# A change to a kernel

A Trainium2 kernel in raw Bass. Each change is traced through the code before it is run; then its result is given, and at the end why.

## The inputs

From the reference program:

~~~python
D_MODEL = 1024
BATCH = 1
SEQ = 512
DEPTH = 2
EPS = 1e-6
RWKV_HEADS = 8
RWKV_HEAD_DIM = 64
RWKV_DIM = RWKV_HEADS * RWKV_HEAD_DIM
DECAY_LORA = 64
AAA_LORA = 64
GATE_LORA = 160
RWKV_IN = 3 * RWKV_DIM + DECAY_LORA + AAA_LORA + GATE_LORA
GN_EPS = 64e-5
MLA_HEADS = 4
MLA_NOPE = 64
MLA_ROPE = 32
MLA_QK = MLA_NOPE + MLA_ROPE
MLA_V = 64
MLA_DIM = MLA_HEADS * MLA_V
Q_LORA = 192
KV_LORA = 128
MLA_IN = Q_LORA + KV_LORA + MLA_ROPE
ROPE_THETA = 10000.0
Q_BLOCK = 128
GMLP_GROUPS = 4
GMLP_GROUP_DIM = 64
GMLP_DIM = GMLP_GROUPS * GMLP_GROUP_DIM
CHUNK = 128
GMLP_IN = 2 * GMLP_DIM
N_IN = RWKV_IN + MLA_IN + GMLP_IN
D_MIX = RWKV_DIM + MLA_DIM + GMLP_DIM
MEM_TOKENS = 256
MEM_HEADS = 4
MEM_HEAD_DIM = 64
MEM_DIM = MEM_HEADS * MEM_HEAD_DIM
N_GROUPS = 4
EXPERTS_PER_GROUP = 8
N_EXPERTS = N_GROUPS * EXPERTS_PER_GROUP
TOP_K = 2
D_EXPERT = 512
MOE_BLOCK = 128
kernel_name = 'hybrid_rwkv7_mla_gmlp_memxattn_hmoe'
~~~

The reference program's inputs, by name, type and shape:

~~~text
x: float32 [1, 512, 1024]
mem: float32 [1, 256, 1024]
positions: int32 [1, 512]
norm_mix_g: float32 [2, 1024]
w_in: float32 [2, 1024, 2688]
shift_mu: float32 [2, 1824]
rwkv_w0: float32 [2, 512]
rwkv_w_up: float32 [2, 64, 512]
rwkv_a0: float32 [2, 512]
rwkv_a_up: float32 [2, 64, 512]
rwkv_g_up: float32 [2, 160, 512]
rwkv_k_k: float32 [2, 512]
rwkv_k_a: float32 [2, 512]
rwkv_r_k: float32 [2, 8, 64]
rwkv_ln_g: float32 [2, 512]
rwkv_ln_b: float32 [2, 512]
mla_q_norm_g: float32 [2, 192]
mla_w_uq: float32 [2, 192, 384]
mla_kv_norm_g: float32 [2, 128]
mla_w_ukv: float32 [2, 128, 512]
mla_q_g: float32 [2, 96]
mla_k_g: float32 [2, 96]
gmlp_v_norm_g: float32 [2, 256]
gmlp_ws: float32 [2, 4, 128, 128]
gmlp_b: float32 [2, 4, 128]
w_out: float32 [2, 1024, 1024]
mem_norm_g: float32 [1024]
mem_w_kv: float32 [1024, 512]
mem_k_g: float32 [64]
norm_mem_g: float32 [2, 1024]
mem_w_q: float32 [2, 1024, 256]
mem_q_g: float32 [2, 64]
mem_w_o: float32 [2, 256, 1024]
norm_ffn_g: float32 [2, 1024]
moe_w_group: float32 [2, 1024, 4]
moe_b_group: float32 [2, 4]
moe_w_expert: float32 [2, 1024, 32]
moe_b_expert: float32 [2, 32]
moe_w1: float32 [2, 32, 1024, 512]
moe_w3: float32 [2, 32, 1024, 512]
moe_w2: float32 [2, 32, 512, 1024]
~~~

## The kernel

This version passes the check below. Parts that the changes do not touch are left out, as marked.

~~~python
import numpy as np
import concourse.bass as bass
from concourse import mybir
from contextlib import ExitStack
F32 = mybir.dt.float32
I32 = mybir.dt.int32
ALU = mybir.AluOpType
ACT = mybir.ActivationFunctionType
AX = mybir.AxisListType.X
P = 128
DEPTH, SEQ, D = 2, 512, 1024
NT = SEQ // P
# ... lines 13 to 18 left out
NG, NE, EPG = 4, 32, 8
DE = 512
HM = DE // P
CAP = 64
# ... lines 23 to 44 left out
        self.sem, self.n = sem, 0
# ... lines 46 to 51 left out
def build(nc, xT_d, memT_d, pos_d, inv_d, colp_d, memcol_d, w_in_d, lora_d, gup_d, gup2_d, wuq_d, wukv_d, wsT_d,
          gb_d, w_out_d, wkv_d, wm_d, wr_d, br_d, we_d, out_d):
    ctx = ExitStack()
    with ctx:
        ys_d = nc.dram_tensor("expert_rows", (NE * CAP + CAP, D), F32, kind="Internal").ap()
        def sb(name, shape, dt=F32):
            return ctx.enter_context(nc.sbuf_tensor(name, shape, dt))
        stage = []
        held = [ExitStack()]
        def sem(name):
            stage.append(held[0].enter_context(nc.semaphore(name)))
            return stage[-1]
# ... lines 64 to 86 left out
        B = [ctx.enter_context(nc.psum_tensor(f"bank{i}", [P, 512], F32)) for i in range(8)]
# ... lines 88 to 90 left out
        arena = sb("arena", [P, 10880])
        ident = sb("ident", [P, P])
        ones_mean = sb("ones_mean", [P, P])
        ones = sb("ones", [P, P])
# ... lines 95 to 97 left out
        before = sb("before", [P, P])
# ... lines 99 to 106 left out
        slot_iota = sb("slot_iota", [P, SEQ])
        slot0 = sb("slot0", [P, NE])
        row_base = sb("row_base", [P, NE + 2])
# ... lines 110 to 144 left out
        def keep_busy(bank, n, w):
            for _ in range(n):
                nc.tensor.matmul(bank[:, 0:w], ident[:, :], mask4[:, 0:w // P, :], start=True, stop=True)
# ... lines 148 to 189 left out
        def heads_summed(bank, src):
            for c in range(RC):
                for i in range(NT):
                    last = nc.tensor.matmul(bank[32 * i:32 * i + 32, 0:P], head_pick[:, c, :],
                                            src[:, c, i * P:(i + 1) * P], start=c == 0, stop=c == RC - 1)
            return last
        def heads_given(bank, c, src):
            return nc.tensor.matmul(bank[:, :], head_give[:, c, :], src, start=True, stop=True)
# ... lines 198 to 212 left out
        def scale_first(eng, lay):
# ... lines 214 to 216 left out
            eng.tensor_tensor(w, w, colp[:, COLS["g_mix"]:COLS["g_mix"] + KD].unsqueeze(2).to_broadcast([P, KD, P]),
# ... lines 218 to 224 left out
        def token_means(eng, i, bank, done, means):
            eng.wait_ge(done, i + 1)
            for k in range(KD):
                last = nc.tensor.matmul(bank[:, 0:P], ones_mean[:, :], sqx[i % 2][:, k, :], start=k == 0,
                                        stop=k == KD - 1)
            last.then_inc(means, 1)
        def token_root(eng, i, bank, means):
            eng.wait_ge(means, i + 1)
            eng.activation(rsx[:, i * P:(i + 1) * P], bank[:, 0:P], ACT.Sqrt,
# ... lines 234 to 307 left out
        with nc.Block() as block:
# ... lines 309 to 321 left out
            def _(eng):
# ... lines 323 to 330 left out
                fill(ones[:, :], 1.0)
# ... lines 332 to 337 left out
                eng.sem_inc(s_gc, 1)
# ... lines 339 to 343 left out
                eng.sem_inc(s_gc, 1)
                fill(before[:, :], 1.0)
                keep(before[:, :], [[1, P]], 0, -1, ALU.is_gt, 0.0)
# ... lines 347 to 378 left out
                g(eng.iota(slot_iota[:, :], pattern=[[1, SEQ]], base=0, channel_multiplier=0,
                           allow_small_or_imprecise_dtypes=True))
                g(eng.iota(slot0[:, :], pattern=[[CAP, NE]], base=0, channel_multiplier=0,
                           allow_small_or_imprecise_dtypes=True))
                for half in range(2):
                    rows = slice(CAP * half, CAP * half + CAP)
                    g(eng.iota(row_base[rows, 0:NE + 1], pattern=[[2 * CAP, NE + 1]], base=half, channel_multiplier=2,
                               allow_small_or_imprecise_dtypes=True))
                    g(eng.iota(row_base[rows, NE + 1:NE + 2], pattern=[[0, 1]], base=0, channel_multiplier=1,
# ... lines 388 to 390 left out
            def _(eng):
# ... lines 392 to 403 left out
                v(eng.tensor_tensor(ang.rearrange("p (i j) -> p i j", i=NT),
                                    pf.unsqueeze(2).to_broadcast([P, NT, HALF]),
                                    small[:, 0:HALF].unsqueeze(1).to_broadcast([P, NT, HALF]), ALU.mult))
# ... lines 407 to 419 left out
                eng.sem_inc(s_done, 1)
# ... lines 421 to 500 left out
        for layer in range(DEPTH):
# ... lines 502 to 547 left out
            with nc.Block() as block:
                @block.sync
                def _(eng):
# ... lines 551 to 562 left out
                    if not layer:
                        eng.wait_ge(s_bl, 1)
                        eng.dma_start(ys_d.rearrange("r (h n) -> (r h) n", h=2).rearrange("(a p) n -> p a n", p=P),
                                      blank.unsqueeze(1).to_broadcast([P, 2 * (NE * CAP + CAP) // P, 512])
# ... lines 567 to 569 left out
                def _(eng):
# ... lines 571 to 573 left out
                    if layer:
                        combine_gather(eng, ys_d[0:NE * CAP, :])
# ... lines 576 to 582 left out
                    eng.sem_inc(s_hg, 1)
# ... lines 584 to 586 left out
                def _(eng):
# ... lines 588 to 625 left out
                    eng.sem_inc(s_b5, 1)
# ... lines 627 to 659 left out
                    eng.sem_inc(s_b8, 1)
# ... lines 661 to 667 left out
                def _(eng):
# ... lines 669 to 714 left out
                    v(eng.tensor_tensor(chunks(X5), chunks(X5),
                                        small[:, 0:16].unsqueeze(2).to_broadcast([P, 16, P]), ALU.subtract))
# ... lines 717 to 758 left out
                def _(eng):
# ... lines 760 to 788 left out
                    if layer:
                        keep_busy(B[7], 10, 4 * P)
# ... lines 791 to 881 left out
            def start_block(eng, step, s):
                for R in HALVES:
                    step(eng.tensor_tensor(even(XLc[R, RH * s:RH * s + RH, :]), even(big[s][R, :, 0, R]),
                                           pair[R, :].unsqueeze(1).to_broadcast([64, RH, 32]), ALU.mult))
                x = even(XLc[:, RH * s:RH * s + RH, :])
                return eng.tensor_tensor(x, x, even1(eye[:, :]).unsqueeze(1).to_broadcast([P, RH, 32]), ALU.add)
# ... lines 888 to 891 left out
            with nc.Block() as block:
                @block.tensor
                def _(eng):
# ... lines 895 to 909 left out
                    for n0 in (0, 2):
# ... lines 911 to 938 left out
                        for s in range(2):
                            n = n0 + s
                            tok = slice(n * P, (n + 1) * P)
                            for q, src in enumerate((vT, BT, kT)):
# ... lines 943 to 949 left out
                                if i > 3 * n0:
                                    keep_busy(B[6], 1, P)
                        keep_busy(B[6], 1, 2 * P)
# ... lines 953 to 1055 left out
                def _(eng):
# ... lines 1057 to 1059 left out
                    for n0 in (0, 2):
                        if n0:
                            eng.wait_ge(s_xa, 22)
                        for R in HALVES:
                            g(eng.tensor_copy(XLc[R, :, :].rearrange("p h (a two) -> p h a two", two=2)[:, :, :, 1],
                                              eye[R, :].rearrange("p (a two) -> p a two", two=2)[:, :, 1]
                                              .unsqueeze(1).to_broadcast([64, 2 * RH, 32])))
# ... lines 1067 to 1069 left out
                        if n0 == 0:
                            g(eng.memset(XU[0][64:128, :, 0:64], 0.0))
                            g(eng.memset(XU[1][64:128, :, 0:64], 0.0))
                            eng.sem_inc(s_xz, 1)
# ... lines 1074 to 1122 left out
                def _(eng):
                    v = vch.on(eng)
                    k = 0
                    for n0 in (0, 2):
# ... lines 1127 to 1154 left out
                        for L in range(5):
                            for q in range(4):
                                k += 1
                                eng.wait_ge(s_t1, k)
                                eng.tensor_tensor(quarter(T1c, q), four(B[q][:, 0:P]),
                                                  lvl[:, L, :].unsqueeze(1).to_broadcast([P, 4, 32]),
# ... lines 1161 to 1185 left out
                        for s in range(2):
# ... lines 1187 to 1208 left out
                            if n == 2:
# ... lines 1210 to 1213 left out
                                eng.tensor_tensor(f, f, g_rs.unsqueeze(2).to_broadcast([P, 16, RN]), ALU.mult)
                            eng.wait_ge(s_st, n + 1)
                            v(eng.tensor_tensor(Stmp, bu, Stmp, ALU.add))
                            for e in range(2):
                                rows = slice(64 * e, 64 * e + 64)
                                last = eng.tensor_tensor(STb[(n + 1) % 2][rows, :, 64 * e:64 * e + 64], Stmp[rows],
                                                         fexp[rows, :, n:n + 1].to_broadcast([64, RC, RN]), ALU.mult)
                            last.then_inc(s_stc, 1)
                            if n < NT - 2:
                                v(eng.tensor_tensor(ST[:, :, :], Stmp,
                                                    fexp[:, :, n:n + 1].to_broadcast([P, RC, RN]), ALU.mult))
# ... lines 1225 to 1311 left out
            with nc.Block() as block:
# ... lines 1313 to 1326 left out
                def _(eng):
                    eng.memset(gn_rs, 0.0).then_inc(s_gz, 1)
                    eng.wait_ge(s_gw, 16)
                    eng.tensor_tensor(wsm, wsm, mask4[:, 2:3, :].to_broadcast([P, 4, P]),
# ... lines 1331 to 1337 left out
                def _(eng):
# ... lines 1339 to 1352 left out
                    def flip_qk(src, h, bank):
                        for i in range(NT):
                            last = nc.tensor.transpose(bank[0:QK, i * P:(i + 1) * P], src[:, i, h, :], ident[:, :])
# ... lines 1356 to 1430 left out
                def _(eng):
# ... lines 1432 to 1447 left out
                    def flipped_out(z, bank):
                        eng.wait_ge(s_qt, z + 1)
                        dst = (qT if z < 4 else kTm)[0:QK, z % 4, :]
                        eng.activation(dst, bank[0:QK, :], ACT.Copy,
# ... lines 1452 to 1504 left out
                def _(eng):
                    v = vch.on(eng)
                    cos_b = cosT[:, :, :].unsqueeze(2).to_broadcast([P, NT, HEADS, HALF])
                    sin_b = sinT[:, :, :].unsqueeze(2).to_broadcast([P, NT, HEADS, HALF])
                    def gn_scale(c):
# ... lines 1510 to 1512 left out
                        eng.sem_inc(s_gx, 1)
# ... lines 1514 to 1523 left out
                    def mix_out(c):
                        eng.wait_ge(s_sp, c + 1)
                        eng.wait_ge(s_gb, 64)
                        eng.scalar_tensor_tensor(out=hT[:, 6 + c, :].rearrange("p (n t) -> p n t", t=P),
                                                 in0=b_mix[c][:, :].rearrange("p (n t) -> p n t", t=P),
                                                 scalar=col("gv_g", c),
                                                 in1=gbb[:, c:c + 1, :].to_broadcast([P, NT, P]),
                                                 op0=ALU.mult, op1=ALU.add).then_inc(s_gm2, 1)
                    eng.tensor_copy(k_sb[:, :, :, NOPE:QK], kr[:, :, :].unsqueeze(2).to_broadcast(
# ... lines 1533 to 1545 left out
                    eng.sem_inc(s_r2, 1)
# ... lines 1547 to 1551 left out
                    eng.tensor_tensor(f, f, qk_rs[:, 0:16].unsqueeze(2).to_broadcast([P, 16, QK]),
# ... lines 1553 to 1557 left out
                    v(eng.tensor_tensor(k_rs, k_rs, kr_sum.unsqueeze(2).to_broadcast([P, NT, HEADS]), ALU.add))
                    eng.sem_inc(s_r2, 1)
# ... lines 1560 to 1562 left out
                    eng.tensor_tensor(f, f, qk_rs[:, 16:32].unsqueeze(2).to_broadcast([P, 16, QK]),
# ... lines 1564 to 1666 left out
            def exp_x(eng, h, i0, i1):
                if i0 == 0:
# ... lines 1669 to 1671 left out
                for i in range(i0, i1):
# ... lines 1673 to 1695 left out
                eng.tensor_scalar(qx[:, c, :], B[4 + c][:, :], col("xq_g"), SCX, ALU.mult, ALU.mult).then_inc(s_q4, 1)
            def query_root(eng, c):
                eng.wait_ge(s_q2, c + 1)
                eng.activation(xf[:, :, 2 * c:2 * c + 2], x_var[:, :, 2 * c:2 * c + 2], ACT.Sqrt,
                               bias=epsc[:, 5:6]).then_inc(s_q3, 1)
            def query_factors(eng, c):
                f = xf[:, :, 2 * c:2 * c + 2]
                eng.wait_ge(s_q3, c + 1)
                eng.reciprocal(f, f).then_inc(s_q5, 1)
                eng.wait_ge(s_q5, c + 1)
            def norm_x(eng, v, h):
                eng.wait_ge(s_xe, 4 * (h + 1))
                v(eng.reciprocal(smx[:, 4 * h:4 * h + 4], smx[:, 4 * h:4 * h + 4]))
                eng.tensor_tensor(Px[h % 2], Px[h % 2],
                                  smx[:, 4 * h:4 * h + 4].unsqueeze(2).to_broadcast([P, NT, MEM]),
                                  ALU.mult).then_inc(s_xn, 1)
            htok = arena[:, 0:4096].rearrange("p (i n) -> p i n", i=NT)
            GE = 4
            GS = GE * CAP
            selg = [arena[:, 4096 + 1024 * z:5120 + 1024 * z].rearrange("p (i s) -> p i s", i=NT) for z in range(2)]
            xgg = [hT[:, 4 * z:4 * z + 4, :].rearrange("p c t -> p (c t)").rearrange("p (k s) -> p k s", k=KD)
                   for z in range(2)]
            hr = [arena[:, 6144 + 512 * u:6656 + 512 * u] for u in range(2)]
            sg = [arena[:, 7168 + 256 * u:7424 + 256 * u].rearrange("p (m s) -> p m s", m=HM) for u in range(2)]
            hid = [arena[:, 7680 + 256 * u:7936 + 256 * u].rearrange("p (m s) -> p m s", m=HM) for u in range(2)]
            ysb = [arena[:, 8192 + 512 * u:8704 + 512 * u] for u in range(2)]
            sel0 = arena[:, 4096:4352].rearrange("p (i s) -> p i s", i=NT)
            xr0 = arena[:, 9216:9728]
            lgT = arena[0:36, 9216:9728]
            xg0, spread = hT[:, 0, :], hT[:, 1, :]
            lg = arena[:, 9728:9872].rearrange("p (i n) -> p i n", i=NT)
            em, oh1, oh2, M, tmp = [arena[:, 9872 + 128 * z:10000 + 128 * z].rearrange("p (i n) -> p i n", i=NT)
                                    for z in range(5)]
            rankm = arena[:, 10512:10656].rearrange("p (e i) -> p e i", i=NT)
            rank = arena[:, 10656:10784].rearrange("p (i n) -> p i n", i=NT)
            gmax, gsum, m1, m2, ratio, _g1, _g2, idx, slot = [small[:, 4 * z:4 * z + 4] for z in range(9)]
            eg, goh, gt = [small[:, 64 + 16 * z:80 + 16 * z].rearrange("p (i n) -> p i n", i=NT) for z in range(3)]
            gates = em
            inside, extra, row33 = gmax, m1, m2
            cntf = small[:, 128:160]
            MORE = 2 * SEQ // CAP
            more_e, more_b, more_n = smalli[0:1, 16:16 + MORE], smalli[0:1, 32:32 + MORE], smalli[0:1, 48:49]
            more_x, more_cum, more_c = cntf[0:1, :], small[0:1, 160:192], small[0:1, 224:256]
            more_f, more_s = small[0:1, 192:192 + MORE], small[0:1, 208:208 + MORE]
# ... lines 1740 to 1746 stand in the diff
            s_sg, s_hd, s_dn, s_ys = sem("silu_done"), sem("hidden_ready"), sem("down_done"), sem("rows_ready")
            s_ml, s_ra = sem("overflow_list"), sem("row_tables")
            row_past = arena[:, 10784:10784 + NE]
            rows_done = 16 * (NE // 2) * layer
            def bc(ap, n):
                return ap.unsqueeze(2).to_broadcast([P, NT, n])
            def row(ap, n):
                return ap.unsqueeze(1).to_broadcast([P, NT, n])
            b_turn = (B[4], B[5], B[0], B[3])
            def flip_h(eng, z):
                if z >= 4:
                    eng.wait_ge(s_htc, z - 3)
                for k in range(4):
                    kk = 4 * (z % 2) + k
                    last = nc.tensor.transpose(b_turn[z % 4][:, k * P:(k + 1) * P],
                                               xT[:, kk, (z // 2) * P:(z // 2 + 1) * P], ident[:, :])
                last.then_inc(s_ht, 1)
            def pe_gather0():
                for i in range(NT):
                    for half in range(2):
                        last = nc.tensor.matmul(B[0][CAP * half:CAP * half + CAP, :], sel0[:, i, :],
                                                htok[:, i, 512 * half:512 * half + 512], start=i == 0,
                                                stop=i == NT - 1)
                return last
            def pe_flip(bank, src):
                for j in range(4):
                    last = nc.tensor.transpose(bank[:, j * P:(j + 1) * P], src[:, j * P:(j + 1) * P], ident[:, :])
                return last
            def pe_up0():
                for k in range(KD):
                    o = (k % 4) * P + (k // 4) * CAP
                    for j in range(2):
# ... lines 1779 to 1787 stand in the diff
            def pe_up_half(u, x, half, bank):
                for k in range(4 * half, 4 * half + 4):
                    for j in range(2):
                        last = nc.tensor.matmul(bank[CAP * j:CAP * j + CAP, :], x[:, k, :], up_w(u, j, k),
                                                start=k == 0, stop=k == KD - 1)
                return last
            def pe_down(u, bank, slot):
                for m in range(HM):
                    for half in range(2):
                        last = nc.tensor.matmul(bank[CAP * half:CAP * half + CAP, :], hid[u][:, m, :],
                                                down_w(slot, m, half), start=m == 0, stop=m == HM - 1)
                return last
            def up_half(bank, half):
                return bank[:, :].rearrange("p (m a s) -> p m a s", m=HM, a=2)[:, :, half, :]
            def store_rows(eng, u, e):
                eng.indirect_dma_start(out=ys_d.rearrange("r (h n) -> (r h) n", h=2),
# ... lines 1804 to 1813 stand in the diff
            def with_gain(eng, z, part, bank, n):
                gain = colp[:, COLS["g_ffn"] + 2 * part:COLS["g_ffn"] + 2 * part + 2]
                return eng.tensor_tensor(xgg[z][:, 2 * part:2 * part + 2, 0:n],
                                         bank[:, :].rearrange("p (k s) -> p k s", k=2)[:, :, 0:n],
                                         gain.unsqueeze(2).to_broadcast([P, 2, n]), ALU.mult)
            with nc.Block() as block:
                @block.sync
                def _(eng):
                    for j in range(3):
                        load_unit(eng, 0, j, 0, s_e[j])
                    eng.wait_ge(s_o, KD)
                    for j in range(2):
                        load_unit(eng, 1, j, 1, s_e[3 + j])
                    eng.wait_ge(s_o, 2 * KD)
                    load_unit(eng, 1, 2, 1, s_e[5])
                    def turn(g, u, ups, downs, start=None, last=False, up_e=None, down_e=None):
                        z, x = u % 2, 1 - u % 2
                        up_e = GE * g + (u + 3) if up_e is None else up_e
                        down_e = GE * g + (u + 2) if down_e is None else down_e
                        if ups:
                            if start is None or start > 1:
                                eng.wait_ge(s_ua, GE * g + (u + 2))
                                load_unit(eng, x, 0, up_e, s_e[3 * x])
                            eng.wait_ge(s_mu, GE * g + (u + 2))
                            load_unit(eng, x, 1, up_e, s_e[3 * x + 1])
                            if start == 0:
                                eng.wait_ge(s_ua, 3)
                                load_unit(eng, 0, 0, 4, s_e[0])
                        if downs:
                            eng.wait_ge(s_dn, GE * g + (u + 1))
                            load_unit(eng, z, 2, down_e, s_e[3 * z + 2])
                        if last and u == GE - 2 and layer < DEPTH - 1:
                            eng.wait_ge(s_ua, NE)
                            load_w_in(eng, slice(layer + 1, layer + 2), (3,))
                    eng.wait_ge(s_ua, 1)
                    load_unit(eng, 0, 0, 2, s_e[0])
                    eng.wait_ge(s_ua, 2)
                    load_unit(eng, 1, 0, 3, s_e[3])
                    eng.wait_ge(s_mu, 1)
                    load_unit(eng, 0, 1, 2, s_e[1])
                    for u in range(GE):
                        turn(0, u, True, True, u)
                    with eng.Fori(1, GROUPS - 1) as g:
                        for u in range(GE):
                            turn(g, u, True, True)
# ... lines 1859 to 1872 left out
                def _(eng):
                    eng.wait_ge(s_wm, 16)
                    eng.tensor_tensor(wmq, wmq, colp[:, COLS["g_mem"]:COLS["g_mem"] + KD].unsqueeze(2)
                                      .to_broadcast([P, KD, 2 * P]), ALU.mult).then_inc(s_wq, 1)
                    eng.tensor_tensor(wr[:, :, :], wr[:, :, :], colp[:, COLS["g_ffn"]:COLS["g_ffn"] + KD].unsqueeze(2)
                                      .to_broadcast([P, KD, NG + NE]), ALU.mult).then_inc(s_wq, 1)
                    eng.wait_ge(s_ra, 2)
                    for n in range(NE + 1 if FINAL else NE):
                        eng.wait_ge(s_ys, n + 3)
                        store_rows(eng, n % 2, n)
                @block.tensor
                def _(eng):
# ... lines 1885 to 1893 left out
                    eng.wait_ge(s_wq, 1)
                    query(eng, 0, 0, KD).then_inc(s_q0, 1)
                    query(eng, 1, 0, 3)
                    query_sums(eng, 0)
                    scores_x(eng, 0)
                    query(eng, 1, 3, KD).then_inc(s_q0, 1)
                    keep_busy(B[6], 3, P)
                    query_sums(eng, 1)
                    flip_x(eng, 0)
                    scores_x(eng, 1)
                    flip_x(eng, 1)
                    keep_busy(B[6], 4, P)
                    pv_x(eng, 0)
                    keep_busy(B[7], 6, P)
                    flip_x(eng, 2)
                    keep_busy(B[7], 4, P)
                    flip_x(eng, 3)
                    keep_busy(B[7], 4, P)
                    pv_x(eng, 1)
                    keep_busy(B[4], 2, P)
                    eng.wait_ge(s_xo, 2)
                    eng.wait_ge(s_wq, 2)
                    for c in range(KD + 2):
                        if c < KD:
                            if c >= 4:
                                eng.wait_ge(s_or, KD + c - 3)
                            for k in range(2):
                                last = nc.tensor.matmul(B[c % 4][:, :], wmo[:, k, c * P:(c + 1) * P], oX[:, k, :],
                                                        start=k == 0, stop=k == 1)
                            last.then_inc(s_o, 1)
                        if c >= 2:
                            eng.wait_ge(s_or, KD + c - 1)
                            last = nc.tensor.matmul(B[6][0:36, :], wr[:, c - 2, :], xT[:, c - 2, :], start=c == 2,
                                                    stop=c == KD + 1)
                    last.then_inc(s_lt, 1)
                    norm_mean(eng, nrm_acc)
                    flip_h(eng, 0)
                    eng.wait_ge(s_ltc, 1)
                    eng.wait_ge(s_rt, NT + 1)
                    for i in range(NT):
                        last = nc.tensor.transpose(B[7][:, i * 36:(i + 1) * 36], lgT[:, i * P:(i + 1) * P],
                                                   ident[0:36, 0:36])
                    last.then_inc(s_lg, 1)
                    for z in range(1, 2 * NT):
# ... lines 1938 to 1952 stand in the diff
                            last = pe_gather_k(z, k, b_gather[part % 2], n)
                        last.then_inc(s_g, 1)
                    def up(g, z, u, half):
                        w = u % 2
                        eng.wait_ge(s_e[3 * w + half], 32 * g + 16 * (u // 2 + 1))
                        pe_up_half(w, xgg[z][:, :, CAP * u:CAP * u + CAP], half, b_up[w]).then_inc(
                            (s_ua, s_mu)[half], 1)
                    def flip(g, u):
                        eng.wait_ge(s_hr, GE * g + (u + 1))
                        pe_flip(b_flip[u % 2], hr[u % 2]).then_inc(s_th, 1)
                    def gather(g, z, u, n=GS):
                        if u == 0:
                            eng.wait_ge(s_sel, g + 2)
                        eng.wait_ge(s_tk, GE * g + (u + 3))
                        gather_part(1 - z, u, n)
                    def down(g, u):
                        w = u % 2
                        eng.wait_ge(s_e[3 * w + 2], 32 * g + 16 * (u // 2 + 1))
                        eng.wait_ge(s_ys, GE * g + (u + 1))
                        eng.wait_ge(s_hd, GE * g + (u + 1))
                        pe_down(w, b_down[w], w).then_inc(s_dn, 1)
                    def turn(g, z, u, more, ahead, n=GS):
                        last = u == GE - 1
                        if ahead:
                            if last:
                                eng.wait_ge(s_tk, GE * g + (GE + 2))
                            up(*((g + 1, 1 - z, 0) if last else (g, z, u + 1)), 0)
                        if more and last:
                            gather(g, z, u, n)
                        flip(g, u)
                        if ahead:
                            if last:
                                eng.wait_ge(s_tk, GE * g + 2 * GE)
                            up(*((g + 1, 1 - z, 0) if last else (g, z, u + 1)), 1)
# ... lines 1987 to 1996 stand in the diff
                    gather_part(0, 2)
                    gather_part(0, 3)
                    eng.wait_ge(s_tk, 4)
                    up(0, 0, 0, 1)
                    up(0, 0, 1, 1)
                    flip(0, 0)
                    up(0, 0, 2, 0)
                    down(0, 0)
                    gather(0, 0, 0)
                    flip(0, 1)
                    up(0, 0, 2, 1)
                    gather(0, 0, 1)
                    down(0, 1)
                    for u in range(2, GE):
                        turn(0, 0, u, True, True)
                    for u in range(GE):
                        turn(1, 1, u, True, True)
                    with eng.Fori(1, GROUPS // 2 - 1) as gg:
                        for z in range(2):
                            for u in range(GE):
                                turn(2 * gg + z, z, u, True, True)
                    for z in range(2):
                        for u in range(GE):
                            turn(GROUPS - 2 + z, z, u, FINAL or z == 0, FINAL or z == 0 or u < GE - 1,
                                 CAP if z else GS)
                    if FINAL:
                        turn(GROUPS, 0, 0, False, False)
                @block.scalar
                def _(eng):
                    norm_squares(eng, 1, nrm_sq, 0, None, ACT.Sqrt)
                    eng.wait_ge(s_q0, 1)
                    eng.activation(qx_sq[:, 0, :], B[4][:, :], ACT.Square).then_inc(s_q1, 1)
                    query_root(eng, 0)
                    exp_x(eng, 0, 0, 4)
                    exp_x(eng, 1, 0, 2)
                    eng.wait_ge(s_q0, 2)
                    eng.activation(qx_sq[:, 1, :], B[5][:, :], ACT.Square).then_inc(s_q1, 1)
                    exp_x(eng, 1, 2, 4)
                    query_root(eng, 1)
                    eng.activation(small[:, 628:629], epsc[:, 2:3], ACT.Exp)
                    copy_x(eng, 0)
                    copy_x(eng, 1)
                    exp_x(eng, 2, 0, 4)
                    exp_x(eng, 3, 0, 4)
# ... lines 2041 to 2049 left out
                    for z in range(2 * NT):
                        eng.wait_ge(s_ht, z + 1)
                        eng.activation(htok[:, z // 2, 512 * (z % 2):512 * (z % 2) + 512], b_turn[z % 4][:, :],
                                       ACT.Copy, scale=rs4[:, z // 2:z // 2 + 1]).then_inc(s_htc, 1)
                    eng.wait_ge(s_gd, 1)
                    eng.activation(eg, eg, ACT.Exp).then_inc(s_ge2, 1)
# ... lines 2056 to 2077 left out
                def _(eng):
                    v = vch.on(eng)
                    def add_out(first):
                        for c in range(KD):
                            eng.wait_ge(s_o, first + c + 1)
                            eng.tensor_tensor(xT[:, c, :], xT[:, c, :], B[c % 4][:, :], ALU.add).then_inc(s_or, 1)
                            if c:
                                norm_add(eng, 1 + first // KD, c - 1, nrm_sq, nrm_acc)
                        norm_add(eng, 1 + first // KD, KD - 1, nrm_sq, nrm_acc)
                    add_out(0)
                    query_out(eng, 0)
                    query_factors(eng, 0)
                    max_x(eng, v, 0)
                    max_x(eng, v, 1)
                    norm_x(eng, v, 0)
                    query_out(eng, 1)
                    query_factors(eng, 1)
                    norm_x(eng, v, 1)
                    max_x(eng, v, 2)
                    max_x(eng, v, 3)
                    norm_x(eng, v, 2)
                    norm_x(eng, v, 3)
                    add_out(KD)
                    norm_factors(eng)
                    eng.wait_ge(s_lg, 1)
                    eng.wait_ge(s_rr, NT + 1)
                    v(eng.tensor_tensor(lg, B[7][:, 0:144].rearrange("p (i n) -> p i n", i=NT), bc(rs4, 36), ALU.mult))
                    v(eng.tensor_tensor(lg, lg, row(brb[:, :], 36), ALU.add))
                    def first_max(src, n, best, out, t):
                        v(eng.tensor_reduce(best, src, AX, ALU.max))
                        v(eng.tensor_tensor(out, src, bc(best, n), ALU.is_ge))
                        v(eng.scalar_tensor_tensor(out=t, in0=out, scalar=-1000.0, in1=row(slot_iota[:, 0:n], n),
                                                   op0=ALU.mult, op1=ALU.add))
                        v(eng.tensor_reduce(idx, t, AX, ALU.min))
                        v(eng.tensor_tensor(out, t, bc(idx, n), ALU.is_equal))
                    first_max(lg[:, :, 0:NG], NG, gmax, goh, gt)
                    v(eng.tensor_tensor(eg, lg[:, :, 0:NG], bc(gmax, NG), ALU.subtract))
                    eng.sem_inc(s_gd, 1)
                    v(eng.tensor_scalar(gt, goh, BIG, -BIG, ALU.mult, ALU.add))
                    v(eng.tensor_tensor(em.rearrange("p i (g n) -> p i g n", g=NG),
                                        lg[:, :, NG:NG + NE].rearrange("p i (g n) -> p i g n", g=NG),
                                        gt.unsqueeze(3).to_broadcast([P, NT, NG, EPG]), ALU.add))
                    first_max(em, NE, m1, oh1, tmp)
                    v(eng.scalar_tensor_tensor(out=em, in0=oh1, scalar=-2 * BIG, in1=em, op0=ALU.mult, op1=ALU.add))
                    first_max(em, NE, m2, oh2, tmp)
                    v(eng.tensor_tensor(M, oh1, oh2, ALU.add))
# ... lines 2124 to 2151 stand in the diff
                    v(eng.tensor_tensor(tmp, oh2, bc(gate2, NE), ALU.mult))
                    v(eng.tensor_tensor(gates, gates, tmp, ALU.add))
                    v(eng.memset(more_x, 0.0))
                    for b in range(1, SEQ // CAP):
                        v(eng.scalar_tensor_tensor(out=more_x, in0=more_c, scalar=float(b * CAP), in1=more_x,
                                                   op0=ALU.is_gt, op1=ALU.add))
                    v(eng.tensor_tensor_scan(more_cum, scan_keep[0:1, 1:1 + NE], more_x, 0.0, ALU.mult, ALU.add))
                    v(eng.tensor_copy(more_n, more_cum[:, NE - 1:NE]))
                    v(eng.tensor_tensor(more_t, slot_iota[0:1, 0:MORE].unsqueeze(2).to_broadcast([1, MORE, NE]),
                                        more_cum.unsqueeze(1).to_broadcast([1, MORE, NE]), ALU.is_ge))
                    v(eng.tensor_reduce(more_f, more_t, AX, ALU.add))
                    v(eng.tensor_scalar(more_f, more_f, float(NE - 1), None, ALU.min))
                    v(eng.tensor_copy(more_e, more_f))
                    v(eng.tensor_tensor(more_t, more_t, more_x.unsqueeze(1).to_broadcast([1, MORE, NE]), ALU.mult))
                    v(eng.tensor_reduce(more_s, more_t, AX, ALU.add))
                    v(eng.scalar_tensor_tensor(out=more_f, in0=more_s, scalar=-1.0, in1=slot_iota[0:1, 1:1 + MORE],
                                               op0=ALU.mult, op1=ALU.add))
                    v(eng.tensor_scalar(more_f, more_f, float(SEQ // CAP - 1), None, ALU.min))
                    v(eng.tensor_copy(more_b, more_f))
                    eng.sem_inc(s_ml, 1)
                    for part in range(2, GE):
                        gather_out(part + 1, 0, part)
                    if FINAL:
                        eng.wait_ge(s_ml, 1)
                        e0 = eng.value_load(more_e[:, 0:1], min_val=0, max_val=NE - 1)
                        b0 = eng.value_load(more_b[:, 0:1], min_val=1, max_val=SEQ // CAP - 1)
                        first = rankm[:, NE, :]
                        v(eng.tensor_scalar(first, rankm[:, bass.ds(e0, 1), :].rearrange("p a i -> p (a i)"),
                                            slot_iota[:, bass.ds(b0 * CAP, 1)], None, ALU.subtract))
                        v(eng.tensor_scalar(inside, first, 0.0, None, ALU.is_ge))
                        v(eng.scalar_tensor_tensor(out=inside, in0=first, scalar=float(CAP), in1=inside,
                                                   op0=ALU.is_lt, op1=ALU.mult))
                        v(eng.tensor_scalar(row33, first, float(NE * CAP), None, ALU.add))
                    for k, (oh, gate) in enumerate(((oh1, gate1), (oh2, gate2))):
                        v(eng.tensor_tensor(tmp, rank, oh, ALU.mult))
                        v(eng.tensor_reduce(slot, tmp, AX, ALU.add))
                        v(eng.tensor_scalar(idx, slot, float(CAP), None, ALU.is_lt))
                        if FINAL:
                            v(eng.tensor_tensor(extra, oh[:, :, bass.ds(e0, 1)].rearrange("p i a -> p (i a)"), inside,
                                                ALU.mult))
                            v(eng.tensor_tensor(idx, idx, extra, ALU.add))
                        v(eng.tensor_tensor(gate, gate, idx, ALU.mult))
                        v(eng.tensor_tensor(tmp, oh, row(slot0[:, :], NE), ALU.mult))
                        v(eng.tensor_reduce(idx, tmp, AX, ALU.add))
                        v(eng.scalar_tensor_tensor(out=slot, in0=slot, scalar=float(CAP - 1), in1=idx,
# ... lines 2197 to 2202 left out
                    def rows_out(g, u, start=False):
# ... lines 2204 to 2207 left out
                        eng.tensor_copy(ysb[w], b_down[w][:, :]).then_inc(s_ys, 1)
# ... lines 2209 to 2212 left out
                    def tokens(g, z, u, ranks, slots):
                        gather_out(GE * g + (GE + u + 1), 1 - z, u, slots)
                        if u == 0 and ranks:
                            select(eng, z, rankm[:, bass.ds(GE * (g + 2), GE), :]).then_inc(s_sel, 1)
                    def turn(g, z, u, more, ranks, start=False, slots=GS):
                        if more and u == GE - 1:
                            tokens(g, z, u, ranks, slots)
                        gate_out(g, u)
                        if more and u < GE - 1:
                            tokens(g, z, u, ranks, slots)
# ... lines 2223 to 2225 left out
                    tokens(0, 0, 0, True, GS)
# ... lines 2227 to 2234 left out
                    for z in range(2):
                        for u in range(GE):
                            turn(GROUPS - 2 + z, z, u, FINAL or z == 0, FINAL and z == 0, slots=CAP if z else GS)
# ... lines 2238 to 2242 left out
            with nc.If(n_more > (1 if FINAL else 0)):
                with nc.Fori(1 if FINAL else 0, n_more) as j:
                    e = nc.values_load(smalli[0:1, bass.ds(16 + j, 1)], min_val=0, max_val=NE - 1)
                    b = nc.values_load(smalli[0:1, bass.ds(32 + j, 1)], min_val=1, max_val=SEQ // CAP - 1)
                    with nc.Block() as block:
# ... lines 2248 to 2253 left out
                        def _(eng):
# ... lines 2255 to 2269 left out
                            for k in range(KD):
                                rows = slice(CAP * (k // 4), CAP * (k // 4) + CAP)
                                nc.tensor.matmul(B[k][:, :], ysb[0][rows, (k % 4) * P:(k % 4 + 1) * P],
                                                 spread[rows, :], start=True,
                                                 stop=True).then_inc(o_sem["add"], 1)
# ... lines 2275 to 2285 left out
                        def _(eng):
                            eng.tensor_tensor(
                                sel0,
                                slot_iota[:, bass.ds(b * CAP, CAP)].unsqueeze(1).to_broadcast([P, NT, CAP]),
                                rankm[:, bass.ds(e, 1), :].rearrange("p a i -> p (a i)").unsqueeze(2)
                                .to_broadcast([P, NT, CAP]), ALU.is_equal).then_inc(o_sem["sel"], 1)
                            eng.wait_ge(o_sem["sel"], 1)
                            for half in range(2):
                                last = eng.tensor_tensor(
                                    hr[1].rearrange("p (i a s) -> p i a s", i=NT, a=2)[:, :, half, :], sel0,
                                    gates[:, :, bass.ds(e, 1)].to_broadcast([P, NT, CAP]), ALU.mult)
# ... lines 2297 to 2299 left out
                            eng.tensor_tensor(xg0.rearrange("p (j a s) -> p j a s", j=4, a=2),
                                              B[2][:, :].rearrange("p (j a s) -> p j a s", j=4, a=2),
                                              gain.unsqueeze(3).to_broadcast([P, 4, 2, CAP]),
# ... lines 2303 to 2308 left out
                                eng.wait_ge(o_sem["add"], k + 1)
# ... lines 2310 to 2318 left out
        with nc.Block() as block:
# ... lines 2320 to 2330 left out
            def _(eng):
                keep_busy(B[7], 10, 4 * P)
# ... lines 2333 to 2341 left out
def pack(inputs):
# ... lines 2343 to 2349 left out
    mu = np.concatenate([i["shift_mu"], zeros(L, 15 * P - i["shift_mu"].shape[1])], 1)
# ... lines 2351 to 2368 left out
    def rows(a):
        k = a.shape[-2] // P
        a = a.reshape(a.shape[:-2] + (k, P, a.shape[-1]))
        return np.moveaxis(a, -2, -3).reshape(a.shape[:-3] + (P, -1))
# ... lines 2373 to 2392 left out
def kernel(**inputs):
# ... lines 2394 to 2397 left out
    for name, a in pack(inputs).items():
        arrays[f"in_{name}"] = a
        args.append(nc.dram_tensor(f"in_{name}", a.shape, mybir.dt.from_np(a.dtype), kind="ExternalInput").ap())
# ... lines 2401 to 2405 left out
~~~

## The check

Each version is built for the chip and then run in the instruction-level simulator with its race detector on. The run must end, and the outputs must be finite and agree with the reference within bounds. A version can fail by a data race, a semaphore race, a deadlock, NaN or inf, wrong values, a read of memory that it has not written, or a refusal by the build. The simulator fills memory that was never written with NaN and refuses most reads of bytes that still belong to an earlier tile.

## Change 1, to the kernel above

~~~diff
--- before.py
+++ after.py
@@ -1740,7 +1740,8 @@
             more_t = arena[0:1, 9216:9216 + MORE * NE].rearrange("p (j e) -> p j e", e=NE)
             s_lt, s_ltc = sem("logits_by_expert"), sem("logits_copied")
             s_lg, s_ht, s_htc = sem("logits"), sem("h_flipped"), sem("h_token_major")
-            s_gd, s_ge2, s_rt2, s_rk = sem("group_logits"), sem("group_exps"), sem("chosen"), sem("ranks")
+            s_gd, s_ge2, s_rt2 = sem("group_logits"), sem("group_exps"), sem("chosen")
+            s_rk, s_ct, s_s0 = sem("ranks"), sem("counts"), sem("selection_of_half")
             s_ed, s_ee = sem("expert_difference"), sem("expert_ratio")
             s_sel, s_g, s_ua = sem("selection"), sem("gathered"), sem("up_half_done")
             s_tk, s_mu, s_hr, s_th = sem("tokens_ready"), sem("up_done"), sem("up_copied"), sem("up_flipped")
@@ -1779,9 +1780,9 @@
                         last = nc.tensor.matmul(B[3][CAP * j:CAP * j + CAP, :], xg0[:, o:o + CAP], up_w(None, j, k),
                                                 start=k == 0, stop=k == KD - 1)
                 return last
-            def pe_gather_k(z, k, bank, n):
+            def pe_gather_k(z, k, bank, n, i0=0, i1=NT):
                 o = GS * (k % 2)
-                for i in range(NT):
+                for i in range(i0, i1):
                     last = nc.tensor.matmul(bank[:, o:o + n], htok[:, i, k * P:(k + 1) * P], selg[z][:, i, 0:n],
                                             start=i == 0, stop=i == NT - 1)
                 return last
@@ -1804,10 +1805,11 @@
                                        out_offset=bass.IndirectOffsetOnAxis(ap=row_at[:, e:e + 1], axis=0),
                                        in_=ysb[u], in_offset=None, bounds_check=2 * (NE * CAP + CAP) - 1,
                                        oob_is_err=False).then_inc(s_yo[u], 16)
-            def select(eng, z, ranks):
-                return eng.tensor_tensor(selg[z].rearrange("p i (e s) -> p i e s", e=GE),
-                                         slot_iota[:, 0:CAP].unsqueeze(1).unsqueeze(1).to_broadcast([P, NT, GE, CAP]),
-                                         ranks.rearrange("p e i -> p i e").unsqueeze(3).to_broadcast([P, NT, GE, CAP]),
+            def select(eng, z, ranks, i0=0, i1=NT):
+                shape = [P, i1 - i0, GE, CAP]
+                return eng.tensor_tensor(selg[z][:, i0:i1, :].rearrange("p i (e s) -> p i e s", e=GE),
+                                         slot_iota[:, 0:CAP].unsqueeze(1).unsqueeze(1).to_broadcast(shape),
+                                         ranks[:, :, i0:i1].rearrange("p e i -> p i e").unsqueeze(3).to_broadcast(shape),
                                          ALU.is_equal)
             GROUPS = NE // GE
             b_up, b_flip, b_down, b_gather = B[0:2], B[2:4], B[4:6], B[6:8]
@@ -1938,15 +1940,12 @@
                         flip_h(eng, z)
                     keep_busy(B[1], 3, 4 * P)
                     eng.wait_ge(s_rt2, 1)
-                    for i in range(NT):
-                        for j in range(i):
-                            nc.tensor.matmul(B[1][:, i * NE:(i + 1) * NE], ones[:, :], M[:, j, :], start=j == 0,
-                                             stop=False)
-                        nc.tensor.matmul(B[1][:, i * NE:(i + 1) * NE], before[:, :], M[:, i, :], start=i == 0,
-                                         stop=True)
-                    for i in range(NT):
-                        last = nc.tensor.matmul(B[2][:, 0:NE], ones[:, :], M[:, i, :], start=i == 0,
-                                                stop=i == NT - 1)
+                    nc.tensor.matmul(B[1][:, 0:NT * NE], before[:, :], M[:, :, :], start=True, stop=False)
+                    for j in range(NT - 1):
+                        later = NT - 1 - j
+                        last = nc.tensor.matmul(B[1][:, (j + 1) * NE:NT * NE], ones[:, :],
+                                                M[:, j, :].unsqueeze(1).to_broadcast([P, later, NE]), start=False,
+                                                stop=j == NT - 2)
                     last.then_inc(s_rk, 1)
                     def gather_part(z, part, n=GS):
                         for k in (2 * part, 2 * part + 1):
@@ -1987,10 +1986,17 @@
                         if more and not last:
                             gather(g, z, u, n)
                         down(g, u)
-                    keep_busy(B[7], 4, P)
+                    keep_busy(B[7], 1, 4 * P)
+                    eng.wait_ge(s_s0, 1)
+                    pe_gather_k(0, 0, b_gather[0], GS, i1=2)
                     eng.wait_ge(s_sel, 1)
-                    gather_part(0, 0)
+                    pe_gather_k(0, 0, b_gather[0], GS, i0=2)
+                    pe_gather_k(0, 1, b_gather[0], GS).then_inc(s_g, 1)
                     gather_part(0, 1)
+                    for i in range(NT):
+                        last = nc.tensor.matmul(B[2][:, 0:NE], ones[:, :], M[:, i, :], start=i == 0,
+                                                stop=i == NT - 1)
+                    last.then_inc(s_ct, 1)
                     eng.wait_ge(s_tk, 2)
                     up(0, 0, 0, 0)
                     up(0, 0, 1, 0)
@@ -2124,28 +2130,31 @@
                     eng.sem_inc(s_rt2, 1)
                     v(eng.tensor_tensor(ratio, m2, m1, ALU.subtract))
                     eng.sem_inc(s_ed, 1)
+                    v(eng.tensor_scalar(tmp, M, 1e5, -1e5, ALU.mult, ALU.add))
+                    eng.wait_ge(s_rk, 1)
+                    v(eng.tensor_tensor(rankm[:, 0:NE, :].rearrange("p e i -> p i e"),
+                                        B[1][:, 0:128].rearrange("p (i n) -> p i n", i=NT), tmp, ALU.add))
+                    select(eng, 0, rankm[:, 0:GE, :], 0, 2).then_inc(s_s0, 1)
+                    select(eng, 0, rankm[:, 0:GE, :], 2, NT).then_inc(s_sel, 1)
+                    select(eng, 1, rankm[:, GE:2 * GE, :]).then_inc(s_sel, 1)
                     eng.wait_ge(s_ge2, 1)
                     v(eng.tensor_reduce(gsum, eg, AX, ALU.add))
                     eng.wait_ge(s_ee, 1)
                     v(eng.scalar_tensor_tensor(out=gate1, in0=ratio, scalar=1.0, in1=gsum, op0=ALU.add, op1=ALU.mult))
                     v(eng.reciprocal(gate1, gate1))
                     v(eng.tensor_tensor(gate2, gate1, ratio, ALU.mult))
-                    eng.wait_ge(s_rk, 1)
-                    v(eng.tensor_scalar(tmp, M, 1e5, -1e5, ALU.mult, ALU.add))
                     v(eng.tensor_copy(rank, B[1][:, 0:128].rearrange("p (i n) -> p i n", i=NT)))
-                    v(eng.tensor_tensor(rankm[:, 0:NE, :].rearrange("p e i -> p i e"), rank, tmp, ALU.add))
                     v(eng.memset(rankm[:, NE:NE + GE, :], -1e5))
-                    v(eng.tensor_copy(more_c, B[2][0:1, 0:NE]))
-                    v(eng.tensor_scalar(row_past, B[2][:, 0:NE], row_base[:, NE + 1:NE + 2], 1e5, ALU.is_le, ALU.mult))
-                    eng.sem_inc(s_ys, 2)
-                    select(eng, 0, rankm[:, 0:GE, :]).then_inc(s_sel, 1)
-                    select(eng, 1, rankm[:, GE:2 * GE, :]).then_inc(s_sel, 1)
                     def gather_out(n, z, part, slots=GS):
                         eng.wait_ge(s_g, n)
                         with_gain(eng, z, part, b_gather[part % 2], slots).then_inc(s_tk, 1)
                     for part in range(2):
                         gather_out(part + 1, 0, part)
                     v = vch.on(eng)
+                    eng.wait_ge(s_ct, 1)
+                    v(eng.tensor_copy(more_c, B[2][0:1, 0:NE]))
+                    v(eng.tensor_scalar(row_past, B[2][:, 0:NE], row_base[:, NE + 1:NE + 2], 1e5, ALU.is_le, ALU.mult))
+                    eng.sem_inc(s_ys, 2)
                     eng.tensor_copy(row_at[:, NE:NE + 1], row_base[:, NE:NE + 1]).then_inc(s_ra, 1)
                     eng.tensor_tensor(row_at[:, 0:NE], row_past, row_base[:, 0:NE], ALU.add).then_inc(s_ra, 1)
                     v(eng.tensor_tensor(gates, oh1, bc(gate1, NE), ALU.mult))
~~~

### Trace

**Step 1. The hunks.**
- Semaphores: `s_ct` and `s_s0` are added.
- `pe_gather_k` gains `i0`, `i1`. It reads `htok` and `selg[z]`.
- `select` gains `i0`, `i1`. It writes part of `selg[z]`.
- Tensor ranks: ten matmuls into `B[1]` become four. The counts into `B[2]` move away.
- Tensor start: `keep_busy` goes from four matmuls of 128 columns to one of 512. Part 0 of the gather waits on `s_s0` and then on `s_sel`. The counts now follow `gather_part(0, 1)` and raise `s_ct`.
- Vector: the `rankm` write and the selects move ahead of the waits on `s_ge2` and `s_ee`. The reads of `B[2]` move behind two `gather_out` calls and a wait on `s_ct`.

**Step 2. Are the ranks in `B[1]` still right?**
The first matmul has `start=True` and covers columns 0:128 with `before` times all four blocks of `M`. `M` is four contiguous blocks of 32, so 128 columns. For j=0, `later` is 3 and columns 32:128 receive `ones` times `M[:, 0, :]` three times. For j=1, columns 64:128 receive block 1 twice. For j=2, columns 96:128 receive block 2. Block 3 thus holds its own prefix plus blocks 0, 1 and 2, as in the old double loop. The bits over 0:128 are set by the first matmul, so `start=False` adds. Columns 0:32 never see `stop=True`; the Trainium skill's PSUM page says that `last_mm` has no observable effect on hardware. The broadcast is on the moving operand only, a zero step in the free dimension. The values hold.

**Step 3. Does the split gather accumulate properly?**
k=0 uses `B[6]` columns 0:256. The first call runs i=0,1 with start at i=0; the second runs i=2,3 with stop at i=3. Only waits stand between them on the tensor queue, so nothing clears their bits. k=1 then starts on columns 256:512, after k=0 is complete; clearing bits leaves its data. `s_g` reaches 1 after k=1, and `gather_part(0, 1)` brings it to 2. `gather_out(1, ...)` and `gather_out(2, ...)` match.

**Step 4. Selection operands and counts.**
With i0=0, i1=2, the output is `[P, 2, 4, 64]`; the iota and the ranks broadcast to the same shape. The halves raise `s_s0` to 1 and `s_sel` to 1; the select of z=1 raises `s_sel` to 2. `gather(0, 0, 0)` waits for g+2 = 2. The `rankm` sum takes one PSUM input and one SBUF input, `tmp`, which is computed before it from `M`. That is legal for VectorE. `rankm[:, 0:8, :]` is filled before the selects read it; the memset touches only 32:36.

**Step 5. Counts in `B[2]` and reuse of `B[1]`.**
The tensor queue issues the counts before `eng.wait_ge(s_tk, 2)`, needing nothing from the later vector reads, so `s_ct` arrives. `flip(0, 0)` overwrites `B[2]` only after `eng.wait_ge(s_tk, 4)`, and `s_tk` 3 and 4 come from the vector loop that follows the reads of `B[2]`. `B[1]` is overwritten by `up(0, 0, 1, 0)` after `s_tk` reaches 2, which follows the vector's `rank` copy. No cycle and no bank overlap appears here. The stores still need `s_ys` at n+3, and the two initial increments follow `row_past`.

**Step 6. Who orders `htok` before the gathers?**
The scalar engine writes it: for z=0..7, `eng.activation(htok[:, z // 2, ...])...then_inc(s_htc, 1)`. The tensor queue waits on `s_htc` only in `flip_h`: `eng.wait_ge(s_htc, z - 3)`. At z=7 that is 4. So the tensor engine knows that z=0..3, meaning `htok[:, 0]` and `htok[:, 1]`, are written. The first half, `pe_gather_k(0, 0, b_gather[0], GS, i1=2)`, reads exactly those blocks and is covered.

The second half, with i=2,3, reads what z=4..7 write. It is preceded only by `eng.wait_ge(s_sel, 1)`. Before the change, that was enough: the vector engine did `eng.wait_ge(s_ge2, 1)` before the selects, and the scalar engine raises `s_ge2` through the exp of `eg`, which follows the whole z loop. `s_sel` at 1 therefore implied `s_htc` at 8 through the scalar queue, which the skill calls strict FIFO.

**Step 7. Is that chain replaced?**
The vector order is now: `s_lg`, `s_rr`, the logits, both `first_max` calls, `M`, `s_rt2`, `ratio`, `s_ed`, `tmp`, `eng.wait_ge(s_rk, 1)`, `rankm`, select half one, select half two (`s_sel`=1), select z=1, and only then `eng.wait_ge(s_ge2, 1)`. `s_lg` and `s_rk` come from the tensor engine. `s_rr` belongs to the normalisation roots and factors; its producer is in left-out lines, but the tensor engine's own wait on `s_rt`, NT+1, stands before the z=1 flip, and the scalar's last z writes depend on flips after it. `s_gd` and `s_ed` are signals toward the scalar engine, not waits on it.

On the tensor side, the lines from the `flip_h` loop to the second gather are all printed: `keep_busy(B[1], ...)`, wait `s_rt2`, rank matmuls, definitions, `keep_busy(B[7], ...)`, wait `s_s0`, gather, wait `s_sel`, gather. None waits on `s_htc` above 4 or on `s_ge2`.

So the scalar's writes of `htok[:, 2]` and `htok[:, 3]` at z=4..7 and the PE reads of columns 0:128 of those blocks have no order between them. The k=1 call and `gather_part(0, 1)` share the gap. Timing may make the writes land first, since the vector routing chain is long, but nothing enforces it.

**Step 8. The other users of that lost edge.**
`up(0, 0, 0, 0)` overwrites `B[0]`, which the scalar reads at z=6. It waits for `s_tk` at 2, and both `gather_out` calls come after the vector's `s_ge2` wait, so this stays ordered. `selg[0]` at arena 4096:5120 is now written earlier; whether some left-out scalar reader of that area remains cannot be seen. The later gathers of the first group, parts 2 and 3, precede `s_tk` 4 but have no wait of their own on the scalar until `s_tk` 2, which does cover them.

**Step 9. Weighing.**
Arithmetic, counts and bank reuse hold. The one fault is the missing order from the scalar writes of `htok` for z=4..7 to the part-0 and part-1 gathers. It is present on every schedule as an unordered pair, and a race detector that works from semaphore order should report it in layer 0. If the scalar were late, stale data would also give wrong values, but the race is met first. The forecast is a data race on `htok` in the arena.

Verdict before the run: it fails with a data race (chance of passing: 8 in 100).

### Result

The version failed with a data race.

~~~text
RaceCondition: Single-core race (core 0)
READ(arena) without proper synchronization with prior op WRITE(arena) which is Activation instruction #251, but this READ is only synchronized with Activation instructions through #250.
Prior Instruction I-5377 : ACT Activation wait:S[h_flipped]>=5 out=[dt.float32@arena_set+2048:[[10880, 128], [1, 512]]] in=[dt.float32@bank4_set:[[512, 128], [1, 512]], 0, dt.float32@small_set+626:[[640, 128], [1, 1]], 0] func=ActivationFunctionType.Copy  update:S[h_token_major]++1
Current Instruction I-4150 :  PE Matmult wait:S[selection]>=1 out=[dt.float32@bank6_set:[[512, 128], [1, 256]]] in=[dt.float32@arena_set+4608:[[10880, 128], [1, 256]], dt.float32@arena_set+2048:[[10880, 128], [1, 128]]] start_tensor_calc=False stop_tensor_calc=False tile_size=(128, 128) tile_position=(0, 0) 
~~~

## Trying a fix

Steps 6 and 7 found it. The ACT write in the message waits `h_flipped`>=5, so it is z=4, writing `htok[:, 2]` at arena+2048; the PE read waits only `selection`>=1. `s_htc` at 8 must precede the `i0=2` call, leaving the `i1=2` half early.

~~~diff
--- before.py
+++ after.py
@@ -1991,4 +1991,5 @@
                     pe_gather_k(0, 0, b_gather[0], GS, i1=2)
                     eng.wait_ge(s_sel, 1)
+                    eng.wait_ge(s_htc, 2 * NT)
                     pe_gather_k(0, 0, b_gather[0], GS, i0=2)
                     pe_gather_k(0, 1, b_gather[0], GS).then_inc(s_g, 1)
~~~

The scalar loop raises `s_htc` once per z, so 8 means that all of `htok` has landed, and every later gather follows that wait in the tensor queue. All eight flips are issued before it, so no cycle arises. The first half stays covered by the 4 reached in `flip_h`. The remaining risk is a second race hidden by the first, such as a left-out reader of the earlier `selg` area; the printed lines show none. Chance of passing: 90 in 100.

The patched version passed the check.

The run confirms that the named pair is ordered and that no further fault shows; the patched version was not run on a chip. The patch cures the fault and keeps the early `i1=2` half. The sentence before the diff, "`s_htc` at 8 must precede the `i0=2` call", is too strong: that call reads columns 0:128, last written at z=6, so 7 is enough. Overlap of the second half with the z=7 copy is given up.

## Why change 1 failed

The deciding rule comes from the Trainium skill's architecture page: engines run in parallel and are ordered only through semaphores. Before the change the vector engine passed `eng.wait_ge(s_ge2, 1)` before it raised `s_sel`, and the exp that raises `s_ge2` follows the whole copy loop on the scalar queue. A chip has no order here either, so stale `htok` could enter the sum.

The trace in hindsight. The forecast was right. Steps 6 and 7 decided it: they found the wait value 4 and the lost `s_ge2` edge.

Step 6 is too wide in "reads what z=4..7 write"; step 7 repeats it with "at z=4..7", and step 9 with "for z=4..7 to the part-0 and part-1 gathers". Those parts use k=0..3, columns 0:512, which only z=4 and z=6 write for blocks 2 and 3. The copies z=5 and z=7 write columns 512:1024, first read by part 2, after `s_tk` reaches 2.

Step 7 also lists "both `first_max` calls"; the code makes three before `M`, on `lg[:, :, 0:NG]` and twice on `em`. This does not touch the argument. Step 8 left open an unseen reader of the `selg[0]` area. The patched version keeps the early select and passes, so the simulator reports no race there.

To carry over. When a signal such as `s_sel` is raised earlier by moving its producer above another wait, list everything that the skipped wait ordered for the signal's consumers. Check that each such buffer, here the `htok` blocks copied by the scalar engine, is still ordered before its consumer, by a wait of the consumer's own or through another chain of waits, as `s_tk` at 2 does for parts 2 and 3.
